# A change to a kernel

A Trainium2 kernel in Tile. Each change is traced through the code before it is run; then its result is given, and at the end why.

## The inputs

From the reference program:

~~~python
D_MODEL = 1024
BATCH = 1
SEQ = 1024
DEPTH = 1
N_HEADS = 8
N_KV_HEADS = 2
HEAD_DIM = 64
Q_WIDTH = N_HEADS * HEAD_DIM
KV_WIDTH = N_KV_HEADS * HEAD_DIM
ROPE_THETA = 500000.0
ROT_FRACTION = 4
IDX_HEADS = 8
IDX_DIM = 64
IDXQ_WIDTH = IDX_HEADS * IDX_DIM
TOPK_MAX = 256
Q_BLOCK = 128
CONV_DIM = 512
CONV_WIDTH = 3
N_BRANCHES = 2
IN_SPLIT_SIZES = (Q_WIDTH, KV_WIDTH, KV_WIDTH, IDXQ_WIDTH, IDX_DIM, IDX_HEADS,
                  CONV_DIM, CONV_DIM, CONV_DIM, N_BRANCHES * D_MODEL)
IN_WIDTH = Q_WIDTH + 2 * KV_WIDTH + IDXQ_WIDTH + IDX_DIM + IDX_HEADS + 3 * CONV_DIM + N_BRANCHES * D_MODEL
N_GROUPS = 4
EXPERTS_PER_GROUP = 8
N_EXPERTS = N_GROUPS * EXPERTS_PER_GROUP
EXPERT_TOPK = 2
D_EXPERT = 512
EXPERT_BLOCK = 128
LN_EPS = 1e-5
DEEPNORM_ALPHA = (2 * DEPTH) ** 0.25
DEEPNORM_BETA = (8 * DEPTH) ** -0.25
kernel_name = "hybrid_dsa_shortconv_hmoe_block"
_drawn_inputs = setup_inputs
def setup_inputs(seed: int = 0) -> dict:
    key = jax.random.key(seed)
    ks = jax.random.split(key, 20)
    nrm = jax.random.normal
    L = DEPTH
    v_lo = Q_WIDTH + KV_WIDTH
    v_hi = v_lo + KV_WIDTH
    w_in = nrm(ks[1], (L, D_MODEL, IN_WIDTH), jnp.float32) * D_MODEL ** -0.5
    w_in = w_in.at[:, :, v_lo:v_hi].multiply(DEEPNORM_BETA)
    return {
        "x": nrm(ks[0], (BATCH, SEQ, D_MODEL), jnp.float32),
        "w_in": w_in,
        "gate_bias": 0.01 * nrm(ks[2], (L, N_BRANCHES * D_MODEL), jnp.float32),
        "w_attn_up": nrm(ks[3], (L, Q_WIDTH, D_MODEL), jnp.float32) * Q_WIDTH ** -0.5 * DEEPNORM_BETA,
        "w_conv_up": nrm(ks[4], (L, CONV_DIM, D_MODEL), jnp.float32) * CONV_DIM ** -0.5 * DEEPNORM_BETA,
        "conv_w": nrm(ks[5], (L, CONV_WIDTH, CONV_DIM), jnp.float32) * CONV_WIDTH ** -0.5,
        "w_out": nrm(ks[6], (L, D_MODEL, D_MODEL), jnp.float32) * D_MODEL ** -0.5 * DEEPNORM_BETA,
        "ln1_g": 1.0 + 0.02 * nrm(ks[7], (L, D_MODEL), jnp.float32),
        "ln1_b": 0.02 * nrm(ks[8], (L, D_MODEL), jnp.float32),
        "router_group_w": nrm(ks[9], (L, D_MODEL, N_GROUPS), jnp.float32) * D_MODEL ** -0.5,
        "router_group_b": 0.01 * nrm(ks[10], (L, N_GROUPS), jnp.float32),
        "router_expert_w": nrm(ks[11], (L, N_GROUPS, D_MODEL, EXPERTS_PER_GROUP), jnp.float32) * D_MODEL ** -0.5,
        "router_expert_b": 0.01 * nrm(ks[12], (L, N_GROUPS, EXPERTS_PER_GROUP), jnp.float32),
        "w_gate_e": nrm(ks[13], (L, N_EXPERTS, D_MODEL, D_EXPERT), jnp.float32) * D_MODEL ** -0.5,
        "w_up_e": nrm(ks[14], (L, N_EXPERTS, D_MODEL, D_EXPERT), jnp.float32) * D_MODEL ** -0.5,
        "w_down_e": nrm(ks[15], (L, N_EXPERTS, D_EXPERT, D_MODEL), jnp.float32) * D_EXPERT ** -0.5 * DEEPNORM_BETA,
        "ln2_g": 1.0 + 0.02 * nrm(ks[16], (L, D_MODEL), jnp.float32),
        "ln2_b": 0.02 * nrm(ks[17], (L, D_MODEL), jnp.float32),
    }
def setup_inputs(seed=0):
    import zlib
    import numpy as np
    out = dict(_drawn_inputs(seed))
    spreads = {}
    factors = {'gate_bias': 41.528,
     'w_attn_up': 3.267,
     'router_group_b': 8.0,
     'router_expert_b': 21.19,
     'ln2_g': 8.152,
     'ln2_b': 8.206}
    for name, (base, spread) in spreads.items():
        noise = np.random.default_rng([zlib.crc32(name.encode()), seed]).standard_normal(out[name].shape)
        drawn = base * np.exp(spread * noise) if base else spread * noise
        out[name] = __import__('jax').numpy.asarray(drawn.astype(out[name].dtype))
    for name, factor in factors.items():
        out[name] = (out[name] * factor).astype(out[name].dtype)
    return out
~~~

## The kernel

This version passes the check below. Parts that the changes do not touch are left out, as marked.

~~~python
import math
from contextlib import ExitStack, contextmanager
import numpy as np
import concourse.bass as bass
import concourse.tile as tile
from concourse import mybir
F32 = mybir.dt.float32
F32R = mybir.dt.float32r
I16 = mybir.dt.int16
U16 = mybir.dt.uint16
I32 = mybir.dt.int32
AF = mybir.ActivationFunctionType
OP = mybir.AluOpType
AX = mybir.AxisListType
P = 128
S = 1024
D = 1024
KT = D // P
NB = S // P
NH = 8
HD = 64
NE = 32
DE = 512
TOPK = 256
LN_EPS = 1e-5
ALPHA = 2.0 ** 0.25
NEG = -1.0e30
NOVF = 15
QUOTA = {"w": 5, "c": 8, "a": 3, "g": 3}
LATE = 20000
AHEAD = 2
BATCH = 6
SPARE = (5, 6, 11)
SPAGES = 8
PREFETCH = 6
FINE = 10
ORDER = (2, 3, 6, 7, 0, 1, 4, 5)
EARLY_OUT = 5
OUT_STEP = 2
SIG = 2
ATH = 1
ROWS_AT = (0, 4)
HOLD = 50
NSQ = 2
OHB = 8
SQT = "g"
E1 = 1
MEMS = 1
G0 = 2
LO0 = 2
ATAG = "c"
OUT_AT = 3
NT = 3
LAST = 4
DVE_NORM = ()
POOL_NORM = ()
FAST = ()
FINISH = {}
LAG = 3
EARLY_FIN = False
ACT_SUB = True
YTAG = {29: "aa", 30: "ac", 31: "cw"}
MINFILL = 400.
MINFILL0 = 500.
FILLEND = 32
ET = mybir.EngineType
def build(tc, I, out):
    nc = tc.nc
    es = ExitStack()
    PSUM = bass.MemoryType.PSUM
    const = es.enter_context(tc.tile_pool(name="const", bufs=1))
    dram = es.enter_context(tc.tile_pool(name="dram", bufs=1, space=bass.MemoryType.DRAM))
    ot_d = dram.tile([P, 4, S], F32, name="ot_d")
    qn_d = dram.tile([S, 512], F32, name="qn_d")
    ga_d = dram.tile([8, P, S], F32, name="ga_d")
    gc_d = dram.tile([8, P, S], F32, name="gc_d")
    h1_d = dram.tile([S, D], F32, name="h1_d")
    y_d = dram.tile([S, D], F32, name="y_d")
    def iota(shape, pattern, base, mult, name, pool=None):
        t = (pool or const).tile(shape, F32, name=name)
        nc.gpsimd.iota(t, pattern=pattern, base=base, channel_multiplier=mult,
                       allow_small_or_imprecise_dtypes=True)
        return t
    bias01 = const.tile([P, 2 * P], F32, name="bias01")
    diff = bias01[:, P:]
    nc.gpsimd.iota(diff, pattern=[[1, P]], base=0, channel_multiplier=-1, allow_small_or_imprecise_dtypes=True)
    identr = const.tile([P, P], F32R, name="identr")
# ... lines 88 to 91 left out
    wis = const.tile([P, NB, 8], F32, name="wis")
    big = es.enter_context(tc.tile_pool(name="big", bufs=16))
    pg = es.enter_context(tc.tile_pool(name="pg", bufs=1))
    def page(name, shape=(P, 1024), dt=F32, tag="w"):
        return pg.tile(list(shape), dt, name=name, tag=tag, bufs=QUOTA[tag])
    def prio(offset):
        @contextmanager
        def g():
            tc.cur_priority += offset
            yield
            tc.cur_priority -= offset
        return g()
    def slot(name, shape=(P, 1024), dt=F32R):
        return big.tile(list(shape), dt, name=name, tag="er")
    def part(name, shape, tag, bufs, dt=F32, pool=None):
        return (pool or kv).tile(list(shape), dt, name=name, tag=tag, bufs=bufs)
    exps = {}
    def split(src, hi, lo, hi_eng="act", lo_eng="dve"):
        if hi_eng == "act":
            exps["last"] = nc.scalar.activation(hi, src, AF.Copy).ins
        else:
            nc.vector.tensor_copy(hi, src)
        eng = nc.vector if lo_eng == "dve" else nc.gpsimd
        i = eng.tensor_tensor(lo, src, hi.bitcast(F32), op=OP.subtract)
        if lo_eng == "dve":
            exps["lo"] = i.ins
    def load_split(src, r, h, l, lo_eng="dve"):
        nc.sync.dma_start(r, src)
        split(r, h, l, lo_eng=lo_eng)
    def mm3(ps, sh, sl, mh, ml, start, stop):
        nc.tensor.matmul(ps, sh, mh, start=start, stop=False)
        nc.tensor.matmul(ps, sh, ml, start=False, stop=False)
        return nc.tensor.matmul(ps, sl, mh, start=False, stop=stop).ins
    dp = ExitStack()
    ps = dp.enter_context(tc.tile_pool(name="ps", bufs=2, space=PSUM))
    def psf(name, shape=(P, 512), tag="f", dt=F32):
        return ps.tile(list(shape), dt, name=name, tag=tag, bufs={"f": 2, "l": 3, "tr": 2, "pv": 1}[tag])
    d0 = ExitStack()
    kv = d0.enter_context(tc.tile_pool(name="kv", bufs=1))
    def load_pair(name, i, cols, tag, w, rtag="w"):
        r = page("wr", [P, 2, cols], tag=rtag)
        h = page("wh", [P, 2, cols], F32R, tag)
        l = page("wl", [P, 2, cols], F32R, tag)
        load_split(I[name][:, 2 * i:2 * i + 2], r, h, l)
        w[0].extend((h[:, 0], h[:, 1]))
        w[1].extend((l[:, 0], l[:, 1]))
# ... lines 138 to 148 left out
    cosb = const.tile([P, NB, 16], F32, name="cosb")
    nc.sync.dma_start(cosb, I["rope"][0])
    sinb = const.tile([P, NB, 16], F32, name="sinb")
    nc.sync.dma_start(sinb, I["rope"][1])
    gbias = const.tile([P, 16], F32, name="gbias")
    nc.sync.dma_start(gbias, I["gate_bias"])
    cw = const.tile([P, 4, 3], F32, name="cw")
    nc.sync.dma_start(cw, I["conv_w"])
    kT = kv.tile([P, 4, S], F32R, name="kT")
    kiT = [page("kiT", dt=F32R, tag="g") for _ in range(2)]
    vhl = kv.tile([P, NB, 2, P], F32R, name="vhl")
    def load_nat(name, cols, tags):
        w = [], []
        for i in range(4):
            load_pair(name, i, cols, tags[i], w, "wg"[i % 2])
        return w
    def proj_nat(w, cols, t):
        p = psf("pj")
        for k in range(KT):
            mm3(p[:, :cols], xh[k][:, t * P:(t + 1) * P], xl[k][:, t * P:(t + 1) * P], w[0][k], w[1][k],
                k == 0, k == KT - 1)
        return p
    def rope(n, t, heads):
        c = cosb[:, t, :][:, None, :].to_broadcast([P, heads, 16])
        s0 = sinb[:, t, 0:8][:, None, :].to_broadcast([P, heads, 8])
        s1 = sinb[:, t, 8:16][:, None, :].to_broadcast([P, heads, 8])
        a = kv.tile([P, 8, 16], F32, name="ropea", tag="ropea", bufs=1)
        b = kv.tile([P, 8, 16], F32, name="ropeb", tag="ropeb", bufs=1)
        a, b = a[:, :heads], b[:, :heads]
        nc.gpsimd.tensor_tensor(b[:, :, 0:8], n[:, :, 8:16], s0, op=OP.mult)
        nc.gpsimd.tensor_tensor(b[:, :, 8:16], n[:, :, 0:8], s1, op=OP.mult)
        nc.gpsimd.tensor_tensor(a, n[:, :, 0:16], c, op=OP.mult)
        nc.gpsimd.tensor_tensor(n[:, :, 0:16], a, b, op=OP.add)
    def stack(n, flip=0):
        st = page("st", [P, NH, 2, HD], F32R, "a")
        n3 = n.rearrange("p (h d) -> p h d", h=NH)
        for a, h0, h1 in ((0, 0, NH - flip), (1, NH - flip, NH)):
            if h1 > h0:
                nc.vector.tensor_copy(st[:, h0:h1, a], n3[:, h0:h1])
                nc.gpsimd.tensor_tensor(st[:, h0:h1, 1 - a], n3[:, h0:h1], st[:, h0:h1, a].bitcast(F32),
                                        op=OP.subtract)
        return st
    def stack_T(st, qT, half):
        tr = psf("tr", (P, 4, P), "tr", F32R)
        for h in range(4):
            nc.tensor.transpose(tr[:, h], st[:, 4 * half + h].rearrange("p a d -> p (a d)"), identr)
        nc.scalar.activation(qT[:, 4 * half:4 * half + 4], tr, AF.Copy)
# ... lines 196 to 222 left out
    for t in range(2, NB):
# ... lines 224 to 229 left out
        for half in range(2):
            stack_T(st, qT, half)
        L = (t + 1) * P
        sc = kv.tile([P, L], F32, name=f"score{t}")
# ... lines 234 to 256 left out
    keys = kv.tile([P, 18 * P], U16, name="keys")
    def topk(blocks):
        ng = len(blocks)
        V = nc.vector
        def tmp(name, dt=F32):
            return const.tile([P, ng], dt, name=f"{name}{blocks[0]}")
        cnt, acc, neg, sg, off, need = [tmp(n) for n in ("cnt", "acc", "neg", "sg", "off", "need")]
        hi, lo, msk = [tmp(n, I32) for n in ("thi", "tlo", "msk")]
        L = [(t + 1) * P for t in blocks]
        key = [keys[:, sum(L[:i]):sum(L[:i + 1])] for i in range(ng)]
        def count(op, dt, c, o):
            for i in range(ng):
                V.tensor_scalar(junk[:, :L[i]], key[i].bitcast(dt), c[:, i:i + 1], None, op0=op, op1=OP.add,
                                accum_out=o[:, i:i + 1])
        def descend(name, base, dt, above=None):
            c = tmp(name)
            V.memset(c, base + 32768.0)
            for bit in range(15, -1, -1):
                count(OP.is_ge, dt, c, cnt)
                if above is not None:
                    V.tensor_tensor(cnt, cnt, above, op=OP.add)
                step = float(1 << bit)
                V.tensor_scalar(acc, cnt, TOPK - 0.5, step, op0=OP.is_ge, op1=OP.mult)
                V.scalar_tensor_tensor(c, acc, -step / 2 if bit else -1.0, c, op0=OP.add, op1=OP.add)
            return c
# ... lines 282 to 287 left out
        above = tmp("above")
        count(OP.is_gt, I16, th, above)
        V.tensor_scalar(neg, th, 0.0, None, op0=OP.is_lt)
        V.tensor_scalar(sg, neg, -2.0, 1.0, op0=OP.mult, op1=OP.add)
        V.tensor_scalar(off, neg, 65535.0, None, op0=OP.mult)
# ... lines 293 to 299 left out
        V.tensor_scalar(msk, neg, 32767.0, None, op0=OP.mult)
        V.tensor_tensor(hi, hi, msk, op=OP.bitwise_xor)
        V.tensor_scalar(hi, hi, 16, None, op0=OP.logical_shift_left)
        V.tensor_tensor(tl, tl, sg, op=OP.mult)
        V.tensor_tensor(lo, tl, off, op=OP.add)
        V.tensor_tensor(hi, hi, lo, op=OP.bitwise_or)
        for i, t in enumerate(blocks):
            s = score[t]
            T = hi.bitcast(F32)[:, i:i + 1]
# ... lines 309 to 316 left out
    def load_col(j, rtag="a"):
        r = page("cr", [P, KT, P], tag=rtag)
        h = page("ch", [P, KT, P], F32R)
        l = page("cl", [P, KT, P], F32R)
        load_split(I["w_ct"][j], r, h, l, "pool")
        return h, l
    def proj_col(j, use):
        h, l = load_col(j)
        for n in range(2):
            c = slice(n * 512, n * 512 + 512)
            p = psf("pc")
            for k in range(KT):
                mm3(p, h[:, k], l[:, k], xh[k][:, c], xl[k][:, c], k == 0, k == KT - 1)
            use(p, c)
    def load_up(name, j, late=False):
        w = page("uw", [P, 2, 4, P], F32R)
        r = page("ur", [P, 4, P], tag="a") if late else part("ur", [P, 4, P], "u", 2)
        load_split(I[name][j], r, w[:, 0], w[:, 1], "pool")
        return w
    convh, convl = [], []
    conv_y = {}
    def conv_in(i):
        cc = page("cc", tag="g")
        proj_col(3 * i, lambda p, c: nc.scalar.activation(cc[:, c], p, AF.Copy))
        proj_col(3 * i + 1, lambda p, c: nc.vector.tensor_tensor(cc[:, c], p, cc[:, c], op=OP.mult))
        y = page("y", tag="g")
        nc.vector.tensor_scalar(y, cc, cw[:, i, 2:3], None, op0=OP.mult)
        nc.vector.scalar_tensor_tensor(y[:, 1:], cc[:, :S - 1], cw[:, i, 1:2], y[:, 1:], op0=OP.mult, op1=OP.add)
        nc.vector.scalar_tensor_tensor(y[:, 2:], cc[:, :S - 2], cw[:, i, 0:1], y[:, 2:], op0=OP.mult, op1=OP.add)
        conv_y[i] = y
    def conv_out(i):
        y = conv_y[i]
        h = page("convh", dt=F32R, tag="c")
        l = page("convl", dt=F32R, tag="c")
        def gated(p, c):
            nc.vector.tensor_tensor(y[:, c], p, y[:, c], op=OP.mult)
            split(y[:, c], h[:, c], l[:, c], lo_eng="pool")
        proj_col(3 * i + 2, gated)
        convh.append(h)
        convl.append(l)
    def up_half(uw, xh, xl, n, p):
        for k in range(4):
            yield mm3(p, uw[:, 0, k], uw[:, 1, k], xh(k), xl(k), k == 0, k == 3)
    def gconv_tile(j):
        uw = load_up("w_cu", j)
        g = page("g", tag="g")
        proj_col(12 + j, lambda p, c: nc.scalar.activation(g[:, c], p, AF.Sigmoid, bias=gbias[:, 8 + j:9 + j],
                                                           scale=1.0))
        for n in range(2):
            c = slice(n * 512, n * 512 + 512)
            p = psf("pu")
            for _ in up_half(uw, lambda k: convh[k][:, c], lambda k: convl[k][:, c], n, p):
                pass
            nc.vector.tensor_tensor(g[:, c], p, g[:, c], op=OP.mult)
        nc.sync.dma_start(gc_d[j], g)
# ... lines 372 to 386 left out
    def load_att(i, c, h, l, tag):
        load_split(ot_d[:, 2 * i:2 * i + 2, c], page("ar", [P, 2, 512], tag=tag)[:, :, :c.stop - c.start], h, l)
# ... lines 389 to 418 left out
    def att_query(b):
        qn = part("aqn", [P, 512], "ah", 2)
        nc.sync.dma_start(qn, qn_d[b * P:(b + 1) * P, :])
        st = stack(qn, 4)
        qTs[b] = page("qT", [P, NH, P], F32R, "a")
        for half in range(2):
            yield 512
            stack_T(st, qTs[b], half)
    probs = {}
    def att_probs(b, hp):
        L = (b + 1) * P
# ... lines 430 to 462 left out
        def products(k0, n):
            for i, w in enumerate(halves[k0]):
                if i:
                    yield 256 * n
                for kk in range(n):
                    k = k0 + kk
                    nc.tensor.matmul(o, vhl[:, k, g], w[:, kk].rearrange("p a q -> p (a q)"), start=k + i == 0,
                                     stop=k == b and i == 1)
# ... lines 471 to 497 left out
    tensor_order.enter_context(tc.manual_schedule(engines={ET.PE}))
# ... lines 499 to 503 left out
    for i in range(FILLEND):
        const_w = MINFILL if i >= 8 else MINFILL0
        if i < len(units):
            L = (units[i][0] + 1) * P
# ... lines 508 to 560 left out
    ovr = es.enter_context(tc.tile_pool(name="ovr", bufs=1, side="right"))
    sp = es.enter_context(tc.tile_pool(name="sp", bufs=SPAGES, side="right"))
    dr = ExitStack()
    rt = dr.enter_context(tc.tile_pool(name="rt", bufs=1, side="right"))
    wr = rt.tile([P, KT, 36], F32, name="wr")
    nc.sync.dma_start(wr, I["w_router"])
    rb = rt.tile([P, 36], F32, name="rb")
    nc.sync.dma_start(rb, I["b_router"].to_broadcast([P, 36]))
    lgt = rt.tile([P, NB, 36], F32, name="lgt")
    ones = rt.tile([P, P], F32, name="ones")
    nc.vector.memset(ones, 1.0)
    woh, wol = {}, {}
    def spage(name, dt=F32):
        return sp.tile([P, 1024], dt, name=name, tag="p")
    def load_out(i):
        if i in (2, 3, 6, 7):
            h, l = spage("woh", F32R), spage("wol", F32R)
        else:
            h = page("woh", dt=F32R, tag="w" if i in (4, 5) else "c")
            l = page("wol", dt=F32R, tag="w" if i in (4, 5) else "c")
        load_split(I["w_out"][:, i], page("wor", tag="c"), h, l)
        woh[i], wol[i] = h, l
    def norm_params(pool, i):
        g = pool("lng")
        nc.sync.dma_start(g, I["ln"][2 * i:2 * i + 1].to_broadcast([P, D]))
        b = pool("lnb")
        nc.sync.dma_start(b, I["ln"][2 * i + 1:2 * i + 2].to_broadcast([P, D]))
        return g, b
    def layer_norm(s, st, g, b, o, sq):
        nc.vector.tensor_scalar(st[:, 1:2], st[:, 0:1], -1.0 / D, None, op0=OP.mult)
        nc.scalar.activation(sq, s, AF.Square, bias=st[:, 1:2], scale=1.0, accum_out=st[:, 2:3])
        nc.vector.scalar_tensor_tensor(o, s, st[:, 1:2], g, op0=OP.add, op1=OP.mult)
        nc.vector.tensor_scalar(st[:, 3:4], st[:, 2:3], 1.0 / D, LN_EPS, op0=OP.mult, op1=OP.add)
        exps["sqrt"] = nc.scalar.activation(st[:, 4:5], st[:, 3:4], AF.Sqrt).ins
        nc.vector.reciprocal(st[:, 5:6], st[:, 4:5])
        for c in (slice(0, D // 2), slice(D // 2, D)):
            exps["h1"] = nc.vector.scalar_tensor_tensor(o[:, c], o[:, c], st[:, 5:6], b[:, c], op0=OP.mult,
                                                        op1=OP.add).ins
# ... lines 599 to 605 left out
    raw0 = [page("er", tag=t) for t in "wcc"] + [rt.tile([P, 1024], F32, name="er")]
# ... lines 607 to 612 left out
    upper = rt.tile([P, P], F32, name="upper")
    nc.gpsimd.iota(upper, pattern=[[1, P]], base=0, channel_multiplier=-1, allow_small_or_imprecise_dtypes=True)
    nc.vector.tensor_scalar(upper, upper, 0.0, None, op0=OP.is_gt)
    V = nc.vector
    gates = const.tile([P, 2, NB], F32, name="gates")
    M = [ovr.tile([P, NB, NE], F32, name=f"M{k}") for k in range(2)]
    R = [rt.tile([P, NB, 2, NE], F32, name=f"R{k}") for k in range(2)]
    msum = rt.tile([P, NB, NE], F32, name="msum")
    mpre = rt.tile([P, NB + 1, NE], F32, name="mpre")
    pos = ovr.tile([P, 2, NB], F32, name="pos")
    V.memset(mpre[:, 0], 0.0)
    early = rt.tile([P, 2 * NE], F32, name="early")
    def choose(b0, b1, inline):
        n = b1 - b0
        bs = slice(b0, b1)
        def small(name, shape):
            return rt.tile([P] + list(shape), F32, name=f"{name}{b0}")
        def first_max(vals, m, name):
            mxv = small(name + "m", [n])
            V.tensor_reduce(mxv, vals, axis=AX.X, op=OP.max)
            eq = small(name + "q", [n, m])
            V.tensor_tensor(eq, vals, mxv[:, :, None].to_broadcast([P, n, m]), op=OP.is_equal)
            V.scalar_tensor_tensor(eq, eq, -64.0, iota32[:, :m][:, None, :].to_broadcast([P, n, m]), op0=OP.mult,
                                   op1=OP.add)
            ix = small(name + "i", [n])
            V.tensor_reduce(ix, eq, axis=AX.X, op=OP.min)
            return mxv, ix
        def onehot(o, ix, m, base):
            V.scalar_tensor_tensor(o, ix[:, :, None].to_broadcast([P, n, m]), base,
                                   iota32[:, :m][:, None, :].to_broadcast([P, n, m]), op0=OP.add, op1=OP.is_equal)
            return o
# ... lines 644 to 655 left out
        def odds():
            ge = small("ge", [n, 4])
            V.tensor_tensor(ge, gl, gmax[:, :, None].to_broadcast([P, n, 4]), op=OP.subtract)
            V.tensor_tensor(v1, v1, v0, op=OP.subtract)
            nc.scalar.activation(ge, ge, AF.Exp)
            nc.scalar.activation(v1, v1, AF.Exp)
            return ge
# ... lines 663 to 671 left out
        def weights(ge):
            pgrp = small("pgrp", [n])
            V.tensor_reduce(pgrp, ge, axis=AX.X, op=OP.add)
            V.tensor_scalar(v0, v1, 1.0, None, op0=OP.add)
            V.tensor_tensor(v0, v0, pgrp, op=OP.mult)
            V.reciprocal(gates[:, 0, bs], v0)
            V.tensor_tensor(gates[:, 1, bs], gates[:, 0, bs], v1, op=OP.mult)
            for k in range(2):
                exps["R"] = nc.gpsimd.tensor_tensor(R[k][:, bs, 1], M[k][:, bs],
                                                    gates[:, k, bs][:, :, None].to_broadcast([P, n, NE]),
                                                    op=OP.mult).ins
        def places():
# ... lines 684 to 696 left out
            for t in range(b0, b1):
                for k in range(2):
                    ohs[t, k] = rt.tile([P, P], F32, name="oh", tag="oh", bufs=OHB)
                    V.tensor_scalar(ohs[t, k], iota128, pos[:, k, t:t + 1], None, op0=OP.is_equal)
            return ohs
        def collect(p, ohs):
            for i, (t, k) in enumerate(ohs):
                nc.tensor.matmul(p[:, 0:2 * NE], ohs[t, k], R[k][:, t].rearrange("p a e -> p (a e)"),
                                 start=i == 0, stop=i == len(ohs) - 1)
        return places, odds, weights, collect
    xns, h1s, mixed = {}, {}, {}
    def mix_step(t, n, k):
        cs, c = slice(t % 2 * P, t % 2 * P + P), slice(n * 512, n * 512 + 512)
        m = mt[t // 2][k // 2][:, k % 2]
        mm3(mixed[t, n], m[:, 0, cs], m[:, 1, cs], woh[k][:, c], wol[k][:, c],
            k == ORDER[0], k == ORDER[-1])
    def mix(t, between):
        xn = xns[t] = page("xn", tag="g")
        nc.sync.dma_start(xn, I["x"][t * P:(t + 1) * P, :])
        st = part("lnst", [P, 8], "lnst", 2, pool=pg)
        if t == 0:
            for n in range(2):
                for u in range(2):
                    mixed[u, n] = psf("mix", tag="f" if u and n else "l")
            for k in ORDER:
                for u in range(2):
                    for n in range(2):
                        mix_step(u, n, k)
        for n in range(2):
            c = slice(n * 512, n * 512 + 512)
            if t > 1:
                mixed[t, n] = psf("mix", tag="l")
                for k in ORDER:
                    mix_step(t, n, k)
            V.scalar_tensor_tensor(xn[:, c], xn[:, c], ALPHA, mixed.pop((t, n)), op0=OP.mult, op1=OP.add,
                                   accum_out=st[:, 6 + n:7 + n])
            if n == 0:
                between()
        V.tensor_tensor(st[:, 0:1], st[:, 6:7], st[:, 7:8], op=OP.add)
        h1 = h1s[t] = page("h1", tag="a")
        layer_norm(xn, st, g1, b1, h1, page("sq", tag=SQT))
        nc.sync.dma_start(h1_d[t * P:(t + 1) * P, :], h1)
    hTs = {}
    def turn(t):
        h1, xn = h1s.pop(t), xns.pop(t)
        hT = hTs[t] = page("h1T", [P, KT, P], tag="a")
        for half in range(2):
            tr = psf("tr", (P, 4, P), "tr")
            for k in range(4):
                kk = 4 * half + k
                nc.tensor.transpose(tr[:, k], h1[:, kk * P:(kk + 1) * P], ident)
            if half and t == NB - 1:
                exps["turned"] = V.tensor_copy(hT[:, 4:8], tr).ins
            else:
                exps["turn"] = nc.scalar.activation(hT[:, 4 * half:4 * half + 4], tr, AF.Copy).ins
        with tc.issue_after(exps["turn"]):
            nc.scalar.activation(xn, h1, AF.Copy, scale=ALPHA)
        nc.sync.dma_start(y_d[t * P:(t + 1) * P, :], xn)
    def logits(t):
        hT = hTs.pop(t)
        p = psf("pj")
        for k in range(KT):
            nc.tensor.matmul(p[:, :36], hT[:, k], wr[:, k], start=k == 0, stop=k == KT - 1)
        V.tensor_tensor(lgt[:, t], p[:, :36], rb, op=OP.add)
    gidx = const.tile([P, NE], I32, name="gidx")
    gate = const.tile([P, NE], F32, name="gate")
    for t in range(NB):
        mix(t, lambda: turn(max(0, t - 1 - (t == 2))) if t > 1 else None)
        for u in range(0 if t == 2 else t - 1, t) if t > 1 else ():
            if u == 1 and t == 2:
                turn(1)
            logits(u)
        if t == BATCH:
            places, odds, weights, collect = choose(0, BATCH, False)
    ohs = places()
    with tc.issue_after(exps["sqrt"]):
        ge = odds()
    turn(NB - 1)
    logits(NB - 1)
    with tc.issue_after(exps["turned"]):
        weights(ge)
    pe = psf("pe", tag="pv")
# ... lines 779 to 783 left out
    def mpage(name, shape=(P, 1024), dt=F32, tag="m", bufs=5):
        return mg.tile(list(shape), dt, name=name, tag=tag, bufs=bufs)
    xg = {}
    def token_rows(i):
        xg[i] = page("xg", tag="a")
        nc.gpsimd.memset(xg[i], 0.0)
    raw, parts, xT, gu, act, hT = {}, {}, {}, {}, {}, {}
    def w_load(i, e, c, load):
        raw[e, c] = [spage("er") if i in SPARE else slot("er", dt=F32) for _ in range(4)]
        for j, r in enumerate(raw[e, c]):
            load(r, c, j)
    lo_tags = []
    def lo_page(j):
        if not lo_tags:
            lo_tags.extend("wwwgwwgg")
        return page("el", dt=F32R, tag=lo_tags.pop(0))
    def split_hi(e, c, j0, j1):
        if j0 == 0:
            parts[e, c] = [], []
        for j in range(j0, j1):
            parts[e, c][0].append(page("eh", dt=F32R, tag="c"))
            nc.scalar.activation(parts[e, c][0][j], raw[e, c][j], AF.Copy)
    def split_lo(e, c, engines):
        hi, lo = parts[e, c]
        r = raw[e, c]
        for eng in engines:
            j = len(lo)
            lo.append(lo_page(j))
            eng.tensor_tensor(lo[j], r[j], hi[j].bitcast(F32), op=OP.subtract)
        if len(lo) == 4:
            raw.pop((e, c))
    def w_split(e, c, pool=True):
        r = raw.pop((e, c))
        hi, lo = parts[e, c] = [], []
        for j in range(4):
            hi.append(page("eh", dt=F32R, tag="c"))
            lo.append(lo_page(j))
            split(r[j], hi[j], lo[j], lo_eng="pool" if pool and j == 3 else "dve")
        exps["ws"], exps["wv"] = exps["last"], exps["lo"]
    def gather(e, gi):
        nc.gpsimd.indirect_dma_start(out=xg[e % 3], out_offset=None, in_=h1_d,
                                     in_offset=bass.IndirectOffsetOnAxis(ap=gi, axis=0),
                                     bounds_check=S - 1, oob_is_err=False)
    def tokens_T(e):
        xT[e] = [mpage(n, [P, KT, P], F32R, "m", 5) for n in ("exh", "exl")]
        for half in range(2):
            tr = ps2.tile([P, 4, P], F32, name="etr", tag="etr")
            for k in range(4):
                kk = 4 * half + k
                nc.tensor.transpose(tr[:, k], xg[e % 3][:, kk * P:(kk + 1) * P], ident)
            split(tr, xT[e][0][:, 4 * half:4 * half + 4], xT[e][1][:, 4 * half:4 * half + 4])
    def gate_up(e, c, half):
        if half == 0:
            gu[e, c] = ps2.tile([P, DE], F32, name=f"gu{c}", tag=f"gu{c}")
        hi, lo = parts[e, c]
        for k in range(4 * half, 4 * half + 4):
            cs = slice((k % 2) * DE, (k % 2 + 1) * DE)
            mm3(gu[e, c], xT[e][0][:, k], xT[e][1][:, k], hi[k // 2][:, cs], lo[k // 2][:, cs], k == 0, k == KT - 1)
        if half == 0:
            return
        p = gu.pop((e, c))
        if c == 0:
            act[e] = mpage("sg", [P, DE], F32, "s", 2)
            nc.scalar.activation(act[e], p, AF.Sigmoid)
        V.tensor_tensor(act[e], p, act[e], op=OP.mult)
    def hidden_T(e):
        hT[e] = mpage("hT", [P, 2, 4, P], F32R, "m", 5)
        tr = ps2.tile([P, 4, P], F32, name="etr", tag="etr")
        for k in range(4):
            nc.tensor.transpose(tr[:, k], act[e][:, k * P:(k + 1) * P], ident)
        split(tr, hT[e][:, 0], hT[e][:, 1])
    def down(e, gt, between=None):
        py = [ps2.tile([P, 512], F32, name="py", tag="py", bufs=2) for _ in range(2)]
        hi, lo = parts[e, 2]
        for k in range(4):
            if between is not None:
                between(k)
            for n in range(2):
                cs = slice(n * 512, n * 512 + 512)
                mm3(py[n], hT[e][:, 0, k], hT[e][:, 1, k], hi[k][:, cs], lo[k][:, cs], k == 0, k == 3)
        if between is not None:
            between(4)
        yo = spage("yo")
        if e == NE - 1:
            keep(e, py, gt)
        for n in range(2):
            nc.scalar.activation(yo[:, n * 512:n * 512 + 512], py[n], AF.Copy, scale=gt)
        return yo
    def scatter(yo, si):
        nc.gpsimd.indirect_dma_start(out=y_d, out_offset=bass.IndirectOffsetOnAxis(ap=si, axis=0),
                                     in_=yo, in_offset=None, bounds_check=S - 1, oob_is_err=False, compute_op=OP.add)
    late = {}
    def keep(e, yo, gt=None):
        oh = spage("loh", F32R)
        yh, yl = (page("yh", [P, 2, 512], F32R, t) for t in YTAG[e])
        V.tensor_scalar(oh, iota_s, gidxf[:, e:e + 1], None, op0=OP.is_equal)
        for n in range(2):
            c = slice(n * 512, n * 512 + 512)
            if gt is None:
                with tc.issue_after(exps["ws"]), tc.issue_after(exps["wv"]):
                    split(yo[:, c], yh[:, n], yl[:, n])
            else:
                nc.scalar.activation(yh[:, n], yo[n], AF.Copy, scale=gt)
                V.scalar_tensor_tensor(yl[:, n], yo[n], gt, yh[:, n].bitcast(F32), op0=OP.mult, op1=OP.subtract)
        late[e] = oh, yh, yl
    sums = {}
    def products(t, which):
        for n in range(2):
            for i in which:
                if i == 0:
                    sums[t, n] = ps2.tile([P, DE], F32, name=f"gu{n}", tag=f"gu{n}")
                oh, yh, yl = late[NE - NT + i][:3]
                for w in (yh, yl):
                    nc.tensor.matmul(sums[t, n], oh[:, t * P:(t + 1) * P], w[:, n], start=i == 0 and w is yh,
                                     stop=i == NT - 1 and w is yl)
    def load_expert(e):
        def load(r, c, j):
            nc.sync.dma_start(r, I["w_e"][e][:, 1024 * (4 * c + j):1024 * (4 * c + j + 1)])
        return load
    chunks = [(0, 0)]
    for e in range(NE - 1):
        chunks += [(e, 1), (e + 1, 0), (e, 2)]
    chunks[-1:] = [(NE - 1, 1), (NE - 2, 2), (NE - 1, 2)]
    def next_load(i):
        if i < len(chunks):
            w_load(i, *chunks[i], load_expert(chunks[i][0]))
    raw[chunks[0]] = raw0
    for i in range(1, PREFETCH):
        next_load(i)
    with tc.manual_schedule(engines={ET.PE, ET.DVE, ET.Activation, ET.Pool}):
        G = nc.gpsimd
        with tc.issue_after(exps["sqrt"]):
            split_hi(*chunks[0], 0, 2)
        with tc.issue_after(exps["turn"]):
            split_hi(*chunks[0], 2, 4)
        for i in range(MEMS):
            token_rows(i)
        split_lo(*chunks[0], [G] * G0)
        with tc.issue_after(exps["R"]):
            split_lo(*chunks[0], [G] * (4 - G0))
            split_hi(*chunks[1], 0, 4)
        places, odds, weights, collect = choose(BATCH, NB, True)
        ohs = places()
        pi = psf("pi", tag="l")
        collect(pi, ohs)
        split_lo(*chunks[1], [G] * E1)
        V.tensor_tensor(gidx, pi[:, 0:NE], early[:, 0:NE], op=OP.add)
        V.tensor_tensor(gate, pi[:, NE:2 * NE], early[:, NE:2 * NE], op=OP.add)
        for e in range(3):
            if e >= MEMS:
                token_rows(e)
            gather(e, gidx[:, e:e + 1])
        pc = psf("pj")
        nc.tensor.matmul(pc[:, :NE], ones, mpre[:, NB], start=True, stop=True)
        cnts = ovr.tile([P, NE], F32, name="cnts")
        V.tensor_copy(cnts, pc[:, :NE])
        dr.close()
        mg = d2.enter_context(tc.tile_pool(name="mg", bufs=1, side="right"))
        ovp = d2.enter_context(tc.tile_pool(name="ovp", bufs=1, side="right"))
        dp.close()
        ps2 = d2.enter_context(tc.tile_pool(name="ps2", bufs=2, space=PSUM))
        split_lo(*chunks[1], [V] * (4 - E1))
        tokens_T(0)
    def rows_first(k):
        if k in ROWS_AT:
            for t in range(2):
                products(t, [ROWS_AT.index(k)])
    meanwhile = {NE - 2: lambda k: hidden_T(NE - 1) if k == 2 else None, NE - 1: rows_first}
    tensor_order = ExitStack()
    tensor_order.enter_context(tc.manual_schedule(engines={ET.PE}))
    if True:
        for i, (e, c) in enumerate(chunks):
            if i == HOLD:
                g2, b2 = norm_params(lambda n: slot(n, dt=F32), 1)
                sqs = [slot("sq", dt=F32) for _ in range(NSQ)]
                for sq in sqs:
                    V.memset(sq[:, 0:1], 0.0)
            next_load(i + PREFETCH)
            if i + 2 < len(chunks):
                w_split(*chunks[i + 2], i + 2 < len(chunks) - LAST)
            if c == 2:
                yo = down(e, gate[:, e:e + 1], meanwhile.get(e))
                if e < NE - NT:
                    scatter(yo, gidx[:, e:e + 1])
                else:
                    if e < NE - 1:
                        keep(e, yo)
                    late[e] += yo,
                continue
            gate_up(e, c, 0)
            if c == 0 and e > 0:
                hidden_T(e - 1)
            if c == 1:
                if e == NE - NT - 1:
                    iota_s = spage("iota_s")
                    nc.gpsimd.iota(iota_s, pattern=[[1, S]], base=0, channel_multiplier=0,
                                   allow_small_or_imprecise_dtypes=True)
                    gidxf = const.tile([P, NE], F32, name="gidxf")
                    V.tensor_copy(gidxf, gidx)
                if e + 1 < NE:
                    tokens_T(e + 1)
                if e + 3 < NE:
                    gather(e + 3, gidx[:, e + 3:e + 4])
            gate_up(e, c, 1)
    warm = const.tile([P, 1], F32, name="warm")
    eps = const.tile([P, 1], F32, name="eps")
    V.memset(eps, LN_EPS)
    def second_norm(rows):
        ys = [slot("yr", dt=F32) for t in range(NB)]
        sts = [mg.tile([P, 8], F32, name="lnst", tag="lnst", bufs=NB) for t in range(NB)]
        for t, y in enumerate(ys):
            nc.sync.dma_start(y, y_d[t * P:(t + 1) * P, :])
        def add(t, n):
            y, c = ys[t], slice(n * 512, n * 512 + 512)
            V.scalar_tensor_tensor(y[:, c], sums[t, n], 1.0, y[:, c], op0=OP.mult, op1=OP.add,
                                   accum_out=sts[t][:, 6 + n:7 + n])
        def square(t):
            y, st, sq = ys[t], sts[t], sqs[t % NSQ]
            if rows:
                V.tensor_scalar(st[:, 1:2], st[:, 6:7], st[:, 7:8], -1.0 / D, op0=OP.add, op1=OP.mult)
            else:
                nc.scalar.activation(sq, y, AF.Copy, accum_out=st[:, 0:1])
                V.tensor_scalar(st[:, 1:2], st[:, 0:1], -1.0 / D, None, op0=OP.mult)
            nc.scalar.activation(sq, y, AF.Square, bias=st[:, 1:2], scale=1.0, accum_out=st[:, 2:3])
        def root(t):
            st = sts[t]
            nc.scalar.activation(st[:, 4:5], st[:, 2:3], AF.Sqrt, bias=eps, scale=1.0 / D)
        def scale(t):
            y, st = ys[t], sts[t]
            if t in DVE_NORM:
                V.scalar_tensor_tensor(y, y, st[:, 1:2], g2, op0=OP.add, op1=OP.mult)
            elif ACT_SUB:
                nc.scalar.activation(y, y, AF.Identity, bias=st[:, 1:2], scale=1.0)
                nc.gpsimd.tensor_tensor(y, y, g2, op=OP.mult)
            else:
                nc.gpsimd.scalar_tensor_tensor(y, y, st[:, 1:2], g2, op0=OP.add, op1=OP.mult)
        def finish(t):
            y, st = ys[t], sts[t]
            if t in POOL_NORM:
                nc.scalar.activation(y, y, AF.Copy, scale=st[:, 5:6])
                nc.gpsimd.tensor_tensor(y, y, b2, op=OP.add)
            else:
                V.scalar_tensor_tensor(y, y, st[:, 5:6], b2, op0=OP.mult, op1=OP.add)
            nc.sync.dma_start(out[t * P:(t + 1) * P, :], y)
        for t in range(NB + LAG):
            if t >= LAG:
                V.reciprocal(sts[t - LAG][:, 5:6], sts[t - LAG][:, 4:5])
            if t < NB and rows:
                products(t, range(NT - 1 if t < 2 else 0, NT))
                add(t, 0)
                add(t, 1)
            if EARLY_FIN and t >= LAG:
                finish(t - LAG)
            if t < NB:
                square(t)
                root(t)
                scale(t)
            if not EARLY_FIN and t >= LAG:
                finish(t - LAG)
    with tc.manual_schedule(engines={ET.DVE, ET.Activation, ET.Pool}):
        nc.scalar.activation(warm, act[NE - 1][:, 0:1], AF.Sqrt, scale=0.0)
        second_norm([late[e] for e in late])
    tensor_order.close()
    nbx = ovr.tile([P, NE], F32, name="nbx")
    nbi = ovr.tile([P, NE], I32, name="nbi")
    V.tensor_scalar(nbi, cnts, 127.0, None, op0=OP.add)
    V.tensor_scalar(nbi, nbi, 7, None, op0=OP.arith_shift_right)
    V.tensor_scalar(nbx, nbi, -1.0, 0.0, op0=OP.add, op1=OP.max)
    oend = const.tile([P, NE], F32, name="oend")
    V.tensor_tensor_scan(oend, nbx, nbx, 0.0, op0=OP.add, op1=OP.bypass)
    obase = ovr.tile([P, NE], F32, name="obase")
    V.tensor_tensor(obase, oend, nbx, op=OP.subtract)
    ovs = const.tile([P, 2, NB], F32, name="ovs")
    ovm = ovr.tile([P, 2, NB], F32, name="ovm")
    for k in range(2):
        tmp = ovr.tile([P, NB, NE], F32, name="tmpo", tag="tmpo")
        V.tensor_tensor(tmp, M[k], obase[:, None, :].to_broadcast([P, NB, NE]), op=OP.mult)
        V.tensor_reduce(ovs[:, k], tmp, axis=AX.X, op=OP.add)
    V.scalar_tensor_tensor(ovs, ovs, 128.0, pos, op0=OP.mult, op1=OP.add)
    V.tensor_scalar(ovm, pos, 128.0, None, op0=OP.is_ge)
    V.scalar_tensor_tensor(ovs, ovs, -127.0, ovm, op0=OP.add, op1=OP.mult)
    V.tensor_scalar(ovs, ovs, -1.0, None, op0=OP.add)
    nov = const.tile([P, 1], I32, name="nov")
    V.tensor_copy(nov, oend[:, NE - 1:NE])
    it = const.tile([P, 1], F32, name="it")
    V.memset(it, 0.0)
    dg = const.tile([P, 2, NB, 2], F32, name="dg")
# ... lines 1071 to 1075 left out
    with tc.For_i(0, n_over, 1):
        ov = ovp.tile([P, 2 * NB], F32, name="ov", tag="ov")
        sc_ = ovp.tile([P, 4], F32, name="osc", tag="osc")
        V.tensor_scalar(sc_[:, 0:1], it, -128.0, None, op0=OP.mult)
        V.tensor_scalar(ov, ovs.rearrange("p k t -> p (k t)"), sc_[:, 0:1], None, op0=OP.add)
        po = ps2.tile([P, DE], F32, name="gu0", tag="gu0")
        for i in range(2 * NB):
            oh = ovp.tile([P, P], F32, name="oh2", tag="oh2", bufs=2)
# ... lines 1084 to 1086 left out
        oi = ovp.tile([P, 16], I32, name="oi", tag="oi")
        og = ovp.tile([P, 4], F32, name="og", tag="og")
        V.tensor_scalar(oi[:, 0:1], po[:, 0:1], 2.0 * S, None, op0=OP.add)
        V.tensor_copy(og[:, 0:1], po[:, 1:2])
        em = ovp.tile([P, NE], F32, name="em", tag="em")
        V.tensor_scalar(em, oend, it, None, op0=OP.is_le, op1=OP.add, accum_out=sc_[:, 1:2])
# ... lines 1093 to 1095 left out
        def load(r, c, j):
            at = oi[:, 1 + 4 * c + j:2 + 4 * c + j]
            nc.gpsimd.indirect_dma_start(out=r, out_offset=None, in_=w_rows,
                                         in_offset=bass.IndirectOffsetOnAxis(ap=at, axis=0),
                                         bounds_check=NE * P * 12 - 1, oob_is_err=False)
        token_rows(0)
        gather(0, oi[:, 0:1])
        for c in range(3):
            w_load(c, 0, c, load)
        tokens_T(0)
        for c in range(2):
            w_split(0, c)
# ... lines 1108 to 1117 left out
        V.tensor_scalar(it, it, 1.0, None, op0=OP.add)
# ... lines 1119 to 1124 left out
    def tiled(m):
        return c(m.reshape(-1, P, m.shape[1]).transpose(1, 0, 2))
# ... lines 1127 to 1153 left out
    half = 8
# ... lines 1155 to 1160 left out
def kernel(**inputs):
    import concourse.bacc as _bacc
    from concourse.bass_utils import run_bass_kernel_spmd as _run
    arrays = pack(inputs)
    nc = _bacc.Bacc("TRN2", target_bir_lowering=False, num_devices=1)
    I = {n: nc.dram_tensor(f"in_{n}", a.shape, mybir.dt.from_np(a.dtype), kind="ExternalInput").ap()
         for n, a in arrays.items()}
    out = nc.dram_tensor("out_h", (S, D), F32, kind="ExternalOutput").ap()
    with tile.TileContext(nc, schedule_with_timeline_sim=True) as tc:
        build(tc, I, out)
    r = _run(nc, [{f"in_{n}": a for n, a in arrays.items()}], core_ids=[0])
    return r.results[0]["out_h"].reshape(1, S, D)
~~~

## The check

Each version is built for the chip and then run in the instruction-level simulator with its race detector on. The run must end, and the outputs must be finite and agree with the reference within bounds. A version can fail by a data race, a semaphore race, a deadlock, NaN or inf, wrong values, a read of memory that it has not written, or a refusal by the build. The simulator fills memory that was never written with NaN and refuses most reads of bytes that still belong to an earlier tile. Tile gives a tile its slot at its first write; tiles of one tag take their slots in the order in which the code first writes them, while other ready work may be reordered; a deadlock over slots is found when the kernel is built.

## Change 1, to the kernel above

~~~diff
--- before.py
+++ after.py
@@ -812,14 +812,16 @@
             eng.tensor_tensor(lo[j], r[j], hi[j].bitcast(F32), op=OP.subtract)
         if len(lo) == 4:
             raw.pop((e, c))
-    def w_split(e, c, pool=True):
-        r = raw.pop((e, c))
-        hi, lo = parts[e, c] = [], []
-        for j in range(4):
+    def w_split(e, c, j0=0, j1=4):
+        if j0 == 0:
+            parts[e, c] = [], []
+        hi, lo = parts[e, c]
+        for j in range(j0, j1):
             hi.append(page("eh", dt=F32R, tag="c"))
             lo.append(lo_page(j))
-            split(r[j], hi[j], lo[j], lo_eng="pool" if pool and j == 3 else "dve")
-        exps["ws"], exps["wv"] = exps["last"], exps["lo"]
+            split(raw[e, c][j], hi[j], lo[j])
+        if j1 == 4:
+            raw.pop((e, c))
     def gather(e, gi):
         nc.gpsimd.indirect_dma_start(out=xg[e % 3], out_offset=None, in_=h1_d,
                                      in_offset=bass.IndirectOffsetOnAxis(ap=gi, axis=0),
@@ -832,7 +834,7 @@
                 kk = 4 * half + k
                 nc.tensor.transpose(tr[:, k], xg[e % 3][:, kk * P:(kk + 1) * P], ident)
             split(tr, xT[e][0][:, 4 * half:4 * half + 4], xT[e][1][:, 4 * half:4 * half + 4])
-    def gate_up(e, c, half):
+    def gate_up(e, c, half, later=None):
         if half == 0:
             gu[e, c] = ps2.tile([P, DE], F32, name=f"gu{c}", tag=f"gu{c}")
         hi, lo = parts[e, c]
@@ -842,17 +844,23 @@
         if half == 0:
             return
         p = gu.pop((e, c))
-        if c == 0:
-            act[e] = mpage("sg", [P, DE], F32, "s", 2)
-            nc.scalar.activation(act[e], p, AF.Sigmoid)
-        V.tensor_tensor(act[e], p, act[e], op=OP.mult)
+        def evict():
+            if c == 0:
+                act[e] = mpage("sg", [P, DE], F32, "s", 2)
+                nc.scalar.activation(act[e], p, AF.Silu)
+            else:
+                V.tensor_tensor(act[e], p, act[e], op=OP.mult)
+        if later is None:
+            evict()
+        else:
+            later.append(evict)
     def hidden_T(e):
         hT[e] = mpage("hT", [P, 2, 4, P], F32R, "m", 5)
         tr = ps2.tile([P, 4, P], F32, name="etr", tag="etr")
         for k in range(4):
             nc.tensor.transpose(tr[:, k], act[e][:, k * P:(k + 1) * P], ident)
         split(tr, hT[e][:, 0], hT[e][:, 1])
-    def down(e, gt, between=None):
+    def down(e, gt, between=None, later=None):
         py = [ps2.tile([P, 512], F32, name="py", tag="py", bufs=2) for _ in range(2)]
         hi, lo = parts[e, 2]
         for k in range(4):
@@ -864,10 +872,15 @@
         if between is not None:
             between(4)
         yo = spage("yo")
-        if e == NE - 1:
-            keep(e, py, gt)
-        for n in range(2):
-            nc.scalar.activation(yo[:, n * 512:n * 512 + 512], py[n], AF.Copy, scale=gt)
+        def evict():
+            if e == NE - 1:
+                keep(e, py, gt)
+            for n in range(2):
+                nc.scalar.activation(yo[:, n * 512:n * 512 + 512], py[n], AF.Copy, scale=gt)
+        if later is None:
+            evict()
+        else:
+            later.append(evict)
         return yo
     def scatter(yo, si):
         nc.gpsimd.indirect_dma_start(out=y_d, out_offset=bass.IndirectOffsetOnAxis(ap=si, axis=0),
@@ -880,8 +893,7 @@
         for n in range(2):
             c = slice(n * 512, n * 512 + 512)
             if gt is None:
-                with tc.issue_after(exps["ws"]), tc.issue_after(exps["wv"]):
-                    split(yo[:, c], yh[:, n], yl[:, n])
+                split(yo[:, c], yh[:, n], yl[:, n])
             else:
                 nc.scalar.activation(yh[:, n], yo[n], AF.Copy, scale=gt)
                 V.scalar_tensor_tensor(yl[:, n], yo[n], gt, yh[:, n].bitcast(F32), op0=OP.mult, op1=OP.subtract)
@@ -949,42 +961,52 @@
             for t in range(2):
                 products(t, [ROWS_AT.index(k)])
     meanwhile = {NE - 2: lambda k: hidden_T(NE - 1) if k == 2 else None, NE - 1: rows_first}
+    pending = []
     tensor_order = ExitStack()
     tensor_order.enter_context(tc.manual_schedule(engines={ET.PE}))
-    if True:
+    with tc.manual_schedule(engines={ET.DVE, ET.Activation, ET.Pool}):
         for i, (e, c) in enumerate(chunks):
             if i == HOLD:
                 g2, b2 = norm_params(lambda n: slot(n, dt=F32), 1)
                 sqs = [slot("sq", dt=F32) for _ in range(NSQ)]
+            if i == HOLD + 2:
                 for sq in sqs:
                     V.memset(sq[:, 0:1], 0.0)
             next_load(i + PREFETCH)
-            if i + 2 < len(chunks):
-                w_split(*chunks[i + 2], i + 2 < len(chunks) - LAST)
+            ahead = chunks[i + 2] if i + 2 < len(chunks) else None
+            if c == 1 and e + 1 < NE:
+                tokens_T(e + 1)
+            due, pending = pending, []
+            for f in due:
+                f()
+            if c == 1 and e + 3 < NE:
+                gather(e + 3, gidx[:, e + 3:e + 4])
+            if ahead:
+                w_split(*ahead, 0, 1)
             if c == 2:
-                yo = down(e, gate[:, e:e + 1], meanwhile.get(e))
+                yo = down(e, gate[:, e:e + 1], meanwhile.get(e), pending if e < NE - 1 else None)
                 if e < NE - NT:
-                    scatter(yo, gidx[:, e:e + 1])
+                    pending.append(lambda e=e, yo=yo: scatter(yo, gidx[:, e:e + 1]))
+                elif e < NE - 1:
+                    pending.append(lambda e=e, yo=yo: keep(e, yo))
+                    pending.append(lambda e=e, yo=yo: late.__setitem__(e, late[e] + (yo,)))
                 else:
-                    if e < NE - 1:
-                        keep(e, yo)
                     late[e] += yo,
+            else:
+                gate_up(e, c, 0)
+                if c == 0 and e > 0:
+                    hidden_T(e - 1)
+            if ahead:
+                w_split(*ahead, 1, 4)
+            if c == 2:
                 continue
-            gate_up(e, c, 0)
-            if c == 0 and e > 0:
-                hidden_T(e - 1)
-            if c == 1:
-                if e == NE - NT - 1:
-                    iota_s = spage("iota_s")
-                    nc.gpsimd.iota(iota_s, pattern=[[1, S]], base=0, channel_multiplier=0,
-                                   allow_small_or_imprecise_dtypes=True)
-                    gidxf = const.tile([P, NE], F32, name="gidxf")
-                    V.tensor_copy(gidxf, gidx)
-                if e + 1 < NE:
-                    tokens_T(e + 1)
-                if e + 3 < NE:
-                    gather(e + 3, gidx[:, e + 3:e + 4])
-            gate_up(e, c, 1)
+            if c == 1 and e == NE - NT - 1:
+                iota_s = spage("iota_s")
+                nc.gpsimd.iota(iota_s, pattern=[[1, S]], base=0, channel_multiplier=0,
+                               allow_small_or_imprecise_dtypes=True)
+                gidxf = const.tile([P, NE], F32, name="gidxf")
+                V.tensor_copy(gidxf, gidx)
+            gate_up(e, c, 1, pending)
     warm = const.tile([P, 1], F32, name="warm")
     eps = const.tile([P, 1], F32, name="eps")
     V.memset(eps, LN_EPS)
~~~

### Trace

**Step 1. The hunks.**
- `w_split` gains `j0, j1`. It drops the Pool option and the writes of `exps["ws"]` and `exps["wv"]`. It touches tags `c` (eh), those of `lo_page`, and `raw`.
- `gate_up` gains `later`. For c == 0, Sigmoid followed by a multiply becomes `AF.Silu`. It touches PSUM `gu0`/`gu1` and tag `s`.
- `down` gains `later`, so the `py` eviction into `yo` (tag `p`) may be deferred.
- `keep` loses its two `issue_after` blocks.
- The main loop now puts DVE, Activation and Pool under `manual_schedule` beside PE. Evictions, scatters and keeps go through `pending`. `tokens_T` moves to the head of a c == 1 iteration, and `w_split` is cut into (0,1) and (1,4). The `sqs` memsets move from i == HOLD to i == HOLD + 2, touching tag `er` (16 slots).

**Step 2. `w_split`: names and the overflow caller.**
In the loop the calls are `w_split(*ahead, 0, 1)` and `w_split(*ahead, 1, 4)`. The first makes the lists and the second extends them, so j runs 0, then 1, 2, 3, and `raw.pop` happens at j1 == 4. The overflow call `w_split(0, c)` takes the defaults and covers all four. The keys "ws" and "wv" were read only in the deleted lines of `keep` among the printed code. Closed.

**Step 3. Silu.**
Formerly sigmoid(p) was multiplied by p for c == 0, and for c == 1 by the second p. Now Silu(p) is written directly and c == 1 multiplies by its own p, which is the same product. ScalarE may read PSUM and write SBUF, and the Trainium skill's page "ScalarE: Activation LUTs" lists Silu among the functions. Values agree.

**Step 4. Does every deferred eviction run before its reader?**
The chunk order is (0,0), (0,1), (1,0), (0,2), (1,1), (2,0), (1,2), and so on, ending (31,1), (30,2), (31,2). That is 1 + 93 = 94 entries with the last replaced by three, giving 96.
- First trip: i=0 is (0,0). Its Silu is pended and runs at the head of i=1. The (0,1) multiply runs at the head of i=2, which is (1,0), and `hidden_T(0)` comes later in that same iteration. `act[0]` is complete by then.
- Last trips: (31,1) at i=93 pends its multiply, which runs at the head of i=94. There `down(30)` calls `hidden_T(31)` at k == 2, after that head. `down(30)` pends its eviction, `keep(30)` and the `__setitem__`, all run at the head of i=95 in that order, and `down(31)` evicts at once because `later` is None.

`rows_first` at i=95 reads `late[29]` and `late[30]`, both present. The lambdas bind `e` and `yo` by default arguments, and `evict` closes over a per-call frame. Nothing is left pending after the loop.

**Step 5. Tags `c` and `m`, and PSUM, under strict order.**
Tag `c` has 8 slots, so chunks i and i+1 fill it. `eh` 0 of chunk i+2 must wait for chunk i's hi[0], freed by PE in `gate_up(i, half 0)`. That needs `xT[e]`, written in an earlier iteration, and a `gu` bank whose older eviction is earlier on the same engines. For j = 2, 3 the second half of `gate_up` frees the pages. It is later in the text, but PE's next work depends on nothing after it. For a `down` chunk, the two `py` banks were evicted three iterations earlier.

Tag `m` at (e,1) holds xT(e), two pages, and takes two more for xT(e+1). hT(e-1) was finished by the preceding `down`. No cycle appears here.

**Step 6. Tag `er` and the moved memset.**
`slot` uses `big` with `bufs=16`, and each chunk loaded there takes four. `SPARE = (5, 6, 11)` is only early. The question is whether the slots demanded before `V.memset(sq[:, 0:1], 0.0)` can all be free when DVE reaches it.

At each iteration `next_load(i + 6)` comes before `w_split` of chunk i+2. The raw slots of a chunk are released once ACT has read them for `hi` and DVE for `lo`; all four `lo` subtractions are now on DVE.

First writes around HOLD = 50, in code order:
- i=49: chunk 55 loads; chunk 51 is split.
- i=50: `g2` and `b2` are loaded; `sqs` are only named by `tile()`; chunk 56 loads; chunk 52 is split.
- i=51: chunk 57 loads; chunk 53 is split.
- i=52: memset sq0, memset sq1; then chunk 58 loads; then chunk 54 is split.

A tile receives its slot at its first write, so naming `sqs` at i=50 reserves nothing. Tiles of one tag are first written in code order, so sq0 follows all four pages of chunk 57.

**Step 7. The count at the memset.**
Everything DVE has done before the memset releases chunks up to 53. Still unreleased: chunk 54 (4), chunk 55 (4), `g2` and `b2` (2, kept for the second norm), chunk 56 (4). That is 14. Chunk 57 wants 4 more, making 18, and sq0 and sq1 make 20. Only 16 exist, so two pages of chunk 57 fit and the third waits for a page of chunk 54. sq0 waits behind it.

Chunk 54's pages are freed by `split(raw[e, c][j], hi[j], lo[j])` at i=52, whose `eng.tensor_tensor(lo, src, ...)` is on DVE. DVE is in `tc.manual_schedule(engines={ET.DVE, ET.Activation, ET.Pool})`, so that subtraction stands behind the memset. The memset waits for the slot and the slot waits for the subtraction: a cycle.

**Step 8. Could anything break it?**
ACT may read chunk 54's first page early, but release needs DVE's read as well. `g2` and `b2` are read only in `second_norm`. Pool no longer takes any `lo` page in this loop. Letting sq0 go ahead of chunk 57 would break the stated first-write order. Even without that order, chunk 57's loads come earlier and need only a free page. Before the change, DVE was not under manual order in this loop, so the memset could be passed by the splits of chunks 52 and 53. That freedom is gone.

**Step 9. Remaining places.**
`gather(e + 3)` still follows `tokens_T(e + 1)`, and its page `xg[e % 3]` was last read for expert e. `iota_s` is written at (28,1), before `keep(29)`. Neither adds a fault.

**Step 10. Forecast.**
The one fault found is the slot cycle at i=52: 20 pages of tag `er` are needed ahead of a DVE memset while only 16 exist, and the releasing read is behind that memset on the same ordered engine. It does not depend on timing and should appear as a deadlock when the kernel is built, before any value is computed.

Verdict before the run: it deadlocks (chance of passing: 7 in 100).

### Result

The version deadlocked.

~~~text
DeadlockException: Deadlock detected!
Tile er_10980 (needed by I-10984, InstDMACopy from kernel.py::913) is waiting for a slot of tag 'er' (without tag= or offset=, a tile's tag is its name) of pool 'big' (bufs=16); all of that tag's slots are held by er_10788, er_10789, er_10790, er_10791, er_10841, er_10842, er_10843, er_10844, er_10920, er_10921, er_10922, er_10923, er_10978, er_10979, lnb_10916, lng_10914.
Tile eh_11115 (needed by I-11117, InstActivation from kernel.py::111) is waiting for a slot of tag 'c' of pool 'pg' (bufs=8); all of that tag's slots are held by eh_10988, eh_11019, eh_11023, eh_11027, eh_11065, eh_11082, eh_11086, eh_11090.
If the tiles on a line above must be live at the same time, raise bufs= for their tag or give some of them another tag.
  line 1191, in kernel: with tile.TileContext(nc, schedule_with_timeline_sim=True) as tc:
~~~

## Trying a fix

Step 7 found this fault: er_10978 and er_10979 are the two pages of chunk 57 that fit, er_10980 the third, and er_10788 to er_10791 chunk 54. The eh_11115 line follows, since DVE stands at the memset. The memset must wait until loads run out.

~~~diff
--- before.py
+++ after.py
@@ -970,5 +970,5 @@
                 g2, b2 = norm_params(lambda n: slot(n, dt=F32), 1)
                 sqs = [slot("sq", dt=F32) for _ in range(NSQ)]
-            if i == HOLD + 2:
+            if i == len(chunks) - LAST:
                 for sq in sqs:
                     V.memset(sq[:, 0:1], 0.0)
~~~

The memset moves to i=92. The last load, chunk 95, is issued at i=89, and chunk 93 is split by the end of i=91. Chunks 94 and 95, g2, b2 and both sq pages then need 12 of 16 slots; eight yr pages later also fit. The memset thus waits on no later DVE read. Remaining risks are a fault that the deadlock hid, in the late keeps or the tail, and Silu in the simulator, which has not yet run. Chance of passing: 80 in 100.

The patched version passed the check.

The message bears out the count, and the pass shows that the check finds no further fault; the patched version was not run on a chip. The patch cures the fault: by `i == len(chunks) - LAST` every needed slot is free without a later DVE read. It gives up only the place `HOLD + 2`. "The memset must wait until loads run out" is too strong: no printed line reads `sq` before the Square writes it, so by the printed lines the memset could also go. The end of the loads is not enough either: by the same count, at i=90 chunks 92 to 95, `g2`, `b2` and both `sq` pages would still want 20 slots, while at i=91 they want 16.

## Why change 1 failed

On a manually ordered engine, a first write must not need a slot whose releasing read stands behind it on that same engine. This follows from first-write slot order and the engine's fixed order. Before the change the memset stood at `i == HOLD`, but DVE was free in the loop, so later splits could pass it.

On a chip. The build stops while the instructions are being ordered, so no program exists and nothing reaches a chip.

The trace in hindsight. Steps 6 and 7 decided it, and step 8 rightly left no way out.

Step 5 is too broad in one number: "the two `py` banks were evicted three iterations earlier". In the steady loop they were allocated three iterations earlier, but the pended eviction runs at the head of the next iteration, so two earlier; for down(31) it is the head of the same iteration. Its conclusion is unaffected. Step 10 counts loosely: 18 pages stand ahead of the first memset, and 20 is the count with `sq0` and `sq1` themselves.

The patched version keeps Silu, the pending order and the `issue_after` removal, and passes the check with them. Step 9 named no second fault, and none appeared.

To carry over. When an engine is put under manual order in a loop, take each first write on that engine and count the slots of the tile's tag that are held or claimed by tiles first written before it, on any engine or queue. Where none is left for it, check that the uses which must free one do not stand behind that write or wait for it through another engine.
